# A change to a kernel

A Trainium2 kernel in raw Bass. Each change is traced through the code before it is run; then its result is given, and at the end why.

## The inputs

From the reference program:

~~~python
D_MODEL = 1024
BATCH = 1
SEQ = 256
DEPTH = 1
DEC_BATCH = 8
DEC_SEQ = 1
PAST_LEN = 2048
PAGE_SIZE = 128
EPS = 1e-6
GDN_HEADS = 8
GDN_DK = 128
GDN_DV = 128
CONV_W = 4
GDN_CHUNK = 64
MLA_HEADS = 8
Q_LORA = 512
KV_LORA = 512
NOPE_DIM = 128
ROPE_DIM = 64
V_DIM = 128
ROPE_THETA = 10000.0
Q_BLOCK = 128
MLA_SCALE = (NOPE_DIM + ROPE_DIM) ** -0.5
D_FF = 4 * D_MODEL
QKV_WIDTH = GDN_HEADS * (2 * GDN_DK + GDN_DV)
Z_WIDTH = GDN_HEADS * GDN_DV
LATENT_WIDTH = KV_LORA + ROPE_DIM
GATE_WIDTH = 2 * D_MODEL
OFF_Z = QKV_WIDTH
OFF_BETA = OFF_Z + Z_WIDTH
OFF_DECAY = OFF_BETA + GDN_HEADS
OFF_QDOWN = OFF_DECAY + GDN_HEADS
OFF_KVDOWN = OFF_QDOWN + Q_LORA
OFF_GATES = OFF_KVDOWN + LATENT_WIDTH
IN_WIDTH = OFF_GATES + GATE_WIDTH
IN_SPLITS = (OFF_Z, OFF_BETA, OFF_DECAY, OFF_QDOWN, OFF_KVDOWN, OFF_GATES)
kernel_name = 'hybrid_gdn_mla_gated_decoder_step'
~~~

The reference program's inputs, by name, type and shape:

~~~text
x_prompt: float32 [1, 256, 1024]
x_sample: float32 [8, 1, 1024]
cache_mla: float32 [1, 160, 128, 576]
state_gdn: float32 [1, 8, 8, 128, 128]
state_conv: float32 [1, 8, 3, 3072]
page_table: int32 [8, 16]
norm_mix: float32 [1, 1024]
w_in: float32 [1, 1024, 7248]
conv_w: float32 [1, 4, 3072]
a_log: float32 [1, 8]
dt_bias: float32 [1, 8]
gdn_norm: float32 [1, 128]
q_a_norm: float32 [1, 512]
w_uq: float32 [1, 512, 1536]
kv_a_norm: float32 [1, 512]
w_uk: float32 [1, 512, 1024]
w_uv: float32 [1, 512, 1024]
q_norm_nope: float32 [1, 128]
q_norm_rope: float32 [1, 64]
k_norm_nope: float32 [1, 128]
k_norm_rope: float32 [1, 64]
w_ya: float32 [1, 1024, 1024]
w_yb: float32 [1, 1024, 1024]
w_o: float32 [1, 1024, 1024]
norm_mlp: float32 [1, 1024]
w_up: float32 [1, 1024, 4096]
w_down: float32 [1, 4096, 1024]
~~~

## The kernel

This version passes the check below. Parts that the changes do not touch are left out, as marked.

~~~python
from contextlib import ExitStack
import numpy as np
import concourse.bass as bass
from concourse import mybir
F32 = mybir.dt.float32
F32R = mybir.dt.float32r
I32 = mybir.dt.int32
U16 = mybir.dt.uint16
ALU = mybir.AluOpType
ACT = mybir.ActivationFunctionType
AX = mybir.AxisListType.X
RMAX = bass.bass_isa.ReduceOp.max
P = 128
# ... lines 14 to 22 left out
ROPE = 64
LW = LAT + ROPE
# ... lines 25 to 27 left out
NT = NS * PAGES
NG = NT // 4
RING = 12
# ... lines 31 to 45 left out
C_ID, C_BD, C_ROT, C_ONE = _col(P), _col(P), _col(P), _col(P)
# ... lines 47 to 60 left out
def constants():
# ... lines 62 to 67 left out
    inv = np.power(np.float32(10000.0), -np.arange(0, ROPE, 2, dtype=np.float32) / np.float32(ROPE)).astype(np.float32)
# ... lines 69 to 131 left out
def build(nc, I, O):
    C_in, ctx = I["consts"], ExitStack()
    with ctx:
        sems = {}
        def S(name):
            if name not in sems:
                sems[name] = ctx.enter_context(nc.semaphore(name))
            return sems[name]
        taken = {}
        def place(name, shape, dt, off):
            off = (off + 31) // 32 * 32
            n = int(np.prod(shape[1:])) * 4
            taken[name] = (off, off + n)
            with ExitStack() as scope:
                if off:
                    scope.enter_context(nc.sbuf_tensor(f"below_{name}", [P, off // 4], F32))
                buffer = scope.enter_context(nc.sbuf_tensor(name, shape, dt))
            return buffer, off + n
# ... lines 150 to 225 left out
        assert e <= taken["nrow"][0]
        e = e2
        rtmp, e = place("rtmp", [P, 2, T], F32, e)
        nmask, e = place("nmask", [P, 16, NS], F32, e)
        rmask, e = place("rmask", [P, 8, NS], F32, e)
        assert e <= taken["sq"][1]
        at = C_BD.start * 4
        mall, e = place("mall", [P, NG, H], F32, at)
        assert e <= C_ROT.stop * 4
        lall, e = place("lall", [P, NG, H], F32, C_COS.start * 4)
        wall, e = place("wall", [P, NG, H], F32, e)
        assert e <= C_SIN.stop * 4
        mfin, e = place("mfin", [P, 3, NS, H], F32, C_NEG.start * 4)
        lfin, e = place("lfin", [P, 2, NS, H], F32, e)
        assert e <= C_NEG.stop * 4
        rwh, e = place("rwh", [64, T], F32R, C_NEG.start * 4)
        assert e <= C_NEG.stop * 4
        lrl, e = place("lrl", [P, T], F32R, taken["krT"][0] + 4 * T)
        lr, e = place("lr", [P, 2, T], F32, taken["krT"][0])
        assert e <= taken["decay_raw"][1]
        o = ATT
        clat, o = place("clat", [P, RING, LAT], F32, o)
        crope, o = place("crope", [P, RING, ROPE], F32, o)
        cTr, o = place("cTr", [P, 4, 512], F32, o)
        cTh, o = place("cTh", [P, 2, 4, P], F32R, o)
        cTl, o = place("cTl", [P, 2, 4, P], F32R, o)
# ... lines 252 to 258 stand in the diff
        kss, o = place("kss", [P, 2, 4, H], F32, o)
        rk, o = place("rk", [P, 2, 4, H], F32, o)
# ... lines 261 to 267 stand in the diff
        dm, o = place("dm", [P, 2, H], F32, o)
        alpha, o = place("alpha", [P, 2, H], F32, o)
        asel, o = place("asel", [P, 1 + H], F32, o)
        gate, o = place("gate", [1, 1], F32, o)
        qeffl, _ = place("qeffl", [P, NS, 4, H], F32R, taken["prows"][0])
        olat, _ = place("olat", [P, NS, 4, H], F32, taken["prows"][0])
        onew, _ = place("onew", [P, NS, 4, H], F32, taken["rpT"][0])
        oseq, _ = place("oseq", [P, 4, H, NS], F32, taken["onew"][0])
        TOP = 212800
        assert o <= taken["ukT01"][0], o
        oT, o = place("oT", [P, H, T], F32, WTS)
        braw, o = place("braw", [P, 2, KC, P], F32, o)
        bwh, o = place("bwh", [P, KC, P], F32R, o)
        bwl, o = place("bwl", [P, KC, P], F32R, o)
        rwl, _ = place("rwl", [64, T], F32R, o)
        rw, o = place("rw", [64, T], F32, o)
        bg, o = place("bg", [P, 2, 64], F32, o)
        colb, o = place("colb", [P, 2, 2, 2], F32, o)
        col2, o = place("col2", [P, 8], F32, o)
        qkv, o = place("qkv", [P, 6, T], F32, o)
        eg, o = place("eg", [P, 2, T], F32, o)
        st, o = place("st", [P, 2, P], F32, o)
        dt_, o = place("dt_", [P, 4, CH], F32, o)
        lT, o = place("lT", [P, 4, CH], F32, o)
        kd, o = place("kd", [P, 4, CH], F32, o)
        vt, o = place("vt", [P, 4, CH], F32, o)
        sst, o = place("sst", [P, NS, 2, P], F32, o)
# ... lines 295 to 343 left out
        ps = ctx.enter_context(nc.psum_tensor("ps", [P, 8, 512], F32))
# ... lines 345 to 383 left out
        B_TR, B_ROPE, B_PAIR, B_ROWS = 3, 4, 5, 7
        KG = [(slice(0, 384), 0, 3, False), (slice(384, 768), 3, 3, False), (slice(768, 1024), 6, 2, True)]
        trp = ps[:, B_TR, :].rearrange("p (c n) -> p c n", c=4)
        def sum_bank(gg):
            return ps[:, B_TR if gg < NG - 2 else B_ROWS, :]
        def latent_bank(s_):
            return sum_bank(4 * s_ + 3).rearrange("p (c n) -> p c n", c=4)
        def rope_scores_of(gg):
            return ps[:, B_ROPE, 256 + 32 * (gg % 2):288 + 32 * (gg % 2)].rearrange("p (t h) -> p t h", h=H)
# ... lines 393 to 396 left out
        def wait(eng, name, value):
            if not isinstance(value, int) or value > 0:
                eng.wait_ge(S(name), value)
        block = ctx.enter_context(nc.Block())
        @block.sync
        def _(sp):
# ... lines 403 to 411 left out
                    sp.dma_start(consts[:, C_COS.start:], C_in[:, C_COS.start:]).then_inc(S("tables_landed"), 16)
                    sp.dma_start(ab[32:40, 0:1], I["a_log"].rearrange("l h -> h l")).then_inc(S("ab_landed"), 16)
                    sp.dma_start(ab[32:40, 1:2], I["dt_bias"].rearrange("l h -> h l")).then_inc(S("ab_landed"), 16)
                    sp.dma_start(ptab[:], I["page_table"].rearrange("b g -> (b g)").rearrange("(o n) -> o n", o=1)).then_inc(S("ptab_landed"), 16)
                if n >= 4:
                    sp.wait_ge(S("w_hi"), n - 3)
                    sp.wait_ge(S("w_lo"), n - 3)
                for at, src in parts:
                    dst = wraw[:, n % 4, at]
                    if isinstance(at, int):
                        dst = dst.rearrange("p (h e) -> p h e", h=src.shape[1])
                    sp.dma_start(dst, src).then_inc(S(f"w_landed{n % 4}"), 16)
            sp.wait_ge(S("chunk_done"), 4 * 3)
            for c in range(2):
                sp.dma_start(ukf[c][:], wuk[:, c, :]).then_inc(S("ukf_landed"), 16)
            sp.wait_ge(S("left_lo"), 4)
            sp.dma_start(ukf[2][:], wuk[:, 2, :]).then_inc(S("ukf_landed"), 16)
            sp.wait_ge(S("w_hi"), 8)
            sp.wait_ge(S("w_lo"), 8)
            sp.dma_start(ukf[3][:], wuk[:, 3, :]).then_inc(S("ukf_landed"), 16)
            sp.wait_ge(S("ptab_landed"), 16)
            def page(u, n):
                pg = sp.value_load(ptab[0:1, bass.ds(n, 1)] if not isinstance(n, int) else ptab[0:1, n:n + 1], min_val=0, max_val=I["cache_mla"].shape[1] - 1)
                rows_ = I["cache_mla"][0][bass.ds(pg, 1), :, :].rearrange("o p n -> p (o n)")
                sp.dma_start(clat[:, u, :], rows_[:, 0:LAT]).then_inc(S(f"page_landed{u}"), 16)
                sp.dma_start(crope[:, u, :], rows_[:, LAT:LW]).then_inc(S(f"page_landed{u}"), 16)
            def turn(n):
# ... lines 439 to 444 stand in the diff
                    sp.wait_ge(S("w_lo"), 9 + n // 4)
                page(n, n)
            def pair_weights(jj):
                b, j = divmod(jj, 6)
                if jj >= 2:
                    sp.wait_ge(S("bw_lo"), jj - 1)
                c0 = P * chunk_column(b, j)
                sp.dma_start(braw[:, jj % 2], win[:, :, c0:c0 + P]).then_inc(S(f"bw_landed{jj % 2}"), 16)
            def pair_columns(x, b):
                return x.rearrange("a (t n) -> a t n", t=3)[:, :, 2 * P * b:2 * P * b + 2 * P]
            def pair_rows_in(b):
                if b >= 1:
                    sp.wait_ge(S("a_read"), a_count(f"out3_{b - 1}"))
                sp.dma_start(scrow[:].rearrange("r (t c) n -> r t (c n)", t=3), pair_columns(I["state_conv"][0].rearrange("b w n -> (b w) n"), b)).then_inc(S("scrow_landed"), 16)
            def pair_loads(b, k):
                if k % 2 == 1 and k < 12 and 6 * b + k // 2 + 3 < 6 * HP:
                    pair_weights(6 * b + k // 2 + 3)
                if k == 2:
                    if b >= 1:
                        sp.wait_ge(S("gdn_out"), 16 * 9 * b)
                    for s_ in range(NS):
                        sp.dma_start(sst[:, s_], I["state_gdn"][0, s_, 2 * b:2 * b + 2].rearrange("h k v -> k h v")).then_inc(S("sst_landed"), 16)
                if k == 12:
                    sp.wait_ge(S("b_read"), b_count(f"rwB_{b}"))
                    sp.dma_start(pair_columns(O["conv_prompt"][0, 0], b), crow[0:3].rearrange("r (t c) n -> r t (c n)", t=3)).then_inc(S("conv_out"), 16)
                    sp.dma_start(pair_columns(O["conv_sample"][0, :, CONVW - 2, :], b), crow[3:11].rearrange("r (t c) n -> r t (c n)", t=3)).then_inc(S("conv_out"), 16)
                if k == 40:
# ... lines 472 to 484 left out
                    sp.wait_ge(S("w_hi"), NP + i - 1)
                    sp.wait_ge(S("w_lo"), NP + i - 1)
                sp.dma_start(wraw2[:, i % 2], win[:, 4 * (i % 2):4 * (i % 2) + 4, z_columns(i):z_columns(i) + 512]).then_inc(S(f"z_landed{i % 2}"), 16)
            def front_loads(i):
                if i == 2:
                    sp.wait_ge(S("qrs_ready"), 1)
                    sp.dma_start(qr64[0:64, :, :], qr[64:128, :, TP:T]).then_inc(S("qr64_landed"), 16)
                    sp.dma_start(qr64[64:128, :, :], qr[0:64, :, TP:T]).then_inc(S("qr64_landed"), 16)
                if i == F_NOPE + 6:
                    sp.wait_ge(S("b_read"), b_count("row5"))
                    for t in range(2):
                        sp.dma_start(O["rows_prompt"][0, 0, P * t:P * t + P, :], ltok[t][:]).then_inc(S("rows_out"), 16)
                    sp.dma_start(O["rows_sample"][0, :, 0, :], ltok[2][0:NS, :]).then_inc(S("rows_out"), 16)
                if i == F_END - 1:
                    sp.wait_ge(S("rows_out"), 48)
                    sp.wait_ge(S("a_read"), a_count(f"pv{H - 1}"))
                    for jj in range(2):
                        pair_weights(jj)
                    pair_rows_in(0)
                if i == B_START - 1:
                    pair_weights(2)
            sp.dma_start(O["conv_sample"][0, :, 0:CONVW - 2, :], I["state_conv"][0, :, 1:CONVW - 1, :]).then_inc(S("conv_shift"), 16)
            for i in range(2 * NT):
                n = (i - 3) // 2 + RING - 8
                if i % 8 == 3 and i >= 16 and n < NT:
                    sp.wait_ge(S("pv_used"), i // 8 - 1)
                    for m in range(n, n + 4):
# ... lines 512 to 517 stand in the diff
                    pair_loads(b, k)
                if i == B_START + HP * B_SLOTS + 1:
                    z_load(0)
                    z_load(1)
                if i == 2 * NT - 3:
                    z_load(2)
                    z_load(3)
            sp.wait_ge(S("group_done"), 3 * NT)
            sp.dma_start(wuvf[:], wuv).then_inc(S("wuvf_landed"), 16)
            for i in range(4, NZ):
                z_load(i)
            def load(ns, r, src):
                sp.wait_ge(S("w_hi"), ns - 3 + 4 * r)
                sp.wait_ge(S("w_lo"), ns - 3 + 4 * r)
                sp.dma_start(wraw2[:, (ns - NM) % 4], src).then_inc(S(f"w_landed{(ns - NM) % 4}"), 16)
            def load_body(ns, r, w, col):
                for u in range(4):
                    load(ns + u, r, w[:, 4 * (u % 2):4 * (u % 2) + 4, bass.ds(col + 512 * (u // 2), 512)])
            for u in range(4):
                if u < 2:
                    sp.wait_ge(S("w_lo"), NM - 1 + u)
                    sp.wait_ge(S("w_hi"), NM - 1 + u)
                else:
                    sp.wait_ge(S("chunk_done"), 4 * (NM - 3 + u))
                sp.dma_start(wraw2[:, u], wya[:, 4 * (u % 2):4 * (u % 2) + 4, 512 * (u // 2):512 * (u // 2) + 512]).then_inc(S(f"w_landed{u}"), 16)
            load_body(NM, 1, wyb, 0)
            load_body(NM, 2, wo, 0)
# ... lines 545 to 569 left out
        def _(g):
# ... lines 571 to 591 left out
            def group(gg, y):
                g.wait_ge(S("ms_ready"), gg + 1)
                nc.gpsimd.tensor_tensor(rk[:, y], kss[:, y], mhalf[:], ALU.pow).then_inc(S("rk_ready"), 1)
                g.wait_ge(S("s_ready"), gg + 1)
                nc.gpsimd.tensor_tensor(gate[:], mhalf[0:1, 0, 0:1], mhalf[0:1, 0, 0:1], ALU.add)
                nc.gpsimd.partition_all_reduce(smax[:].rearrange("p t h -> p (t h)"), ssc[:, y].rearrange("p t h -> p (t h)"), P, RMAX).then_inc(S("smax_ready"), 1)
            for gg in range(NG):
                group(gg, gg % 2)
        @block.scalar
        def _(act):
# ... lines 602 to 613 left out
            def hi(n):
# ... lines 615 to 618 left out
                nc.scalar.activation(hi_of(n), wraw[:, n % 4], ACT.Copy).then_inc(S("w_hi"), 1)
# ... lines 620 to 624 left out
            def drain(n, j, q, dst):
                act.wait_ge(S("chunk_done"), 4 * n + j + 1)
                nc.scalar.activation(dst, ps[:, q % 4, 0:T], ACT.Copy).then_inc(S("acc_act"), 1)
            def weigh_banks(n, q0, x, c0, col):
                for j in range(4):
# ... lines 630 to 634 left out
                    nc.scalar.activation(x[:, j, :], b_, ACT.Copy, scale=par[:, col + j:col + j + 1]).then_inc(S("acc_act"), 1)
            def x_chunk(c):
                act.wait_ge(S("xT_done"), c + 1)
                nc.scalar.activation(xT[:, c, :], ps[:, XBANK[c], 0:T], ACT.Copy).then_inc(S("x_odd"), 1)
            def x_high(half):
                act.wait_ge(S("x_made"), half + 1)
                nc.scalar.activation(Ah[:, 4 * half:4 * half + 4, :], xn[:, 4 * half:4 * half + 4, :], ACT.Copy).then_inc(S("left_hi"), 1)
# ... lines 642 to 661 left out
            nc.scalar.activation(ch[:], kv[:], ACT.Copy).then_inc(S("left_hi"), 1)
# ... lines 663 to 674 left out
            nc.scalar.activation(qdh[:], qd[:], ACT.Copy).then_inc(S("left_hi"), 1)
# ... lines 676 to 700 left out
            act.wait_ge(S("chunk_done"), 4 * NF)
            for h in range(0, H, 2):
                act.wait_ge(S("ukT_done"), h + 1)
                nc.scalar.activation(ukT[h], ps[:, 4 + h % 4, :], ACT.Copy).then_inc(S("ukT_act"), 1)
            def turned_page(n):
                if n < 2:
                    act.wait_ge(S("tr_done"), n + 1)
                    nc.scalar.activation(cTr[:, :, tokens(n)], trp, ACT.Copy).then_inc(S("ct_raw"), 1)
                else:
                    act.wait_ge(S("tr_landed"), 16 * (n - 1))
                    if n == 4:
                        act.wait_ge(S("first_scores"), 1)
                    nc.scalar.activation(cTr[:, :, tokens(n)].bitcast(U16).rearrange("p c (t x) -> p x c t", x=2), turned[:, n % 2].bitcast(U16).rearrange("p (x c t) -> p x c t", x=2, c=4), ACT.Copy).then_inc(S("ct_raw"), 1)
                act.wait_ge(S("ct_raw"), n + 1)
                wait(act, "group_done", 3 * (n - 1))
                nc.scalar.activation(cTh[:, n % 2], cTr[:, :, tokens(n)], ACT.Copy).then_inc(S("ct_hi"), 1)
            def squares(n, j):
                k, (_, h0, count, scored) = 3 * n + j, KG[j]
                act.wait_ge(S("group_done"), k + 1)
                if j == 0 and n % 4 == 0:
                    wait(act, "rk_ready", n // 4 - 1)
                    wait(act, "s_half", n // 4 - 1)
                wait(act, "ksq_ready", k)
                if scored and n >= 4:
                    nc.scalar.activation(sparts[:, n // 4 % 2, n % 4, :], ps[:, k % 3, P * count:P * count + H], ACT.Copy)
                for h in range(count):
# ... lines 727 to 735 stand in the diff
                wait(act, "lall_done", gg - 1)
                if gg % 4:
                    wait(act, "acc_done", gg - 1)
                    nc.scalar.activation(alpha[:, gg % 2], dm[:, gg % 2], ACT.Exp)
                nc.scalar.activation(pst[:, gg % 2, :, 0:8], ssc[:, gg % 2], ACT.Exp).then_inc(S("pst_ready"), 1)
            def pair_high(jj):
                act.wait_ge(S(f"bw_landed{jj % 2}"), 16 * (jj // 2 + 1))
                if jj >= 1:
                    act.wait_ge(S("a_done"), a_count(f"p{(jj - 1) % 6}_{(jj - 1) // 6}"))
                nc.scalar.activation(bwh[:], braw[:, jj % 2], ACT.Copy).then_inc(S("bw_hi"), 1)
            def decay_steps(i):
                if i == 0:
                    act.wait_ge(S("rows_out"), 48)
                    act.wait_ge(S("a_read"), a_count(f"pv{H - 1}"))
                    act.wait_ge(S("ab_landed"), 32)
                    nc.scalar.activation(ab[32:40, 2:3], ab[32:40, 0:1], ACT.Exp).then_inc(S("decay_act"), 1)
                    act.wait_ge(S("nabs_ready"), 1)
                    nc.scalar.activation(gw[32:40, 3], gw[32:40, 2], ACT.Exp).then_inc(S("decay_act"), 1)
                if i == 1:
                    act.wait_ge(S("decay_act"), 2)
                    nc.scalar.activation(gw[32:40, 4], gw[32:40, 3], ACT.Ln, bias=1.0).then_inc(S("decay_act"), 1)
                if i == 2:
                    act.wait_ge(S("rw_clear"), 1)
                    nc.scalar.activation(rw[0:8, :], decay_raw[0:8, :], ACT.Sigmoid).then_inc(S("decay_act"), 1)
                if i == 3:
                    pair_high(0)
# ... lines 762 to 764 left out
            def front_act(i):
                if F_NOPE <= i < F_NOPE + 6:
                    k = i - F_NOPE
                    rows_, c0, n_ = P if k < 4 else NS, LAT * (k % 2), LAT if k % 2 == 0 else ROPE
                    nc.scalar.activation(ltok[k // 2][0:rows_, c0:c0 + n_], rows_out(f"row{k}")[0:rows_, 0:n_], ACT.Copy).then_inc(S("b_read"), 1)
# ... lines 770 to 776 left out
                if 1 <= h < H + 1:
                    g_ = h - 1
                    act.wait_ge(S("inv_ready"), g_ + 1)
                    nc.scalar.activation(pr[:, g_ % 3, 0:128], pr[:, g_ % 3, 0:128], ACT.Copy, scale=ls[:, g_, 0:1])
                    nc.scalar.activation(pr[:, g_ % 3, 128:384], pr[:, g_ % 3, 128:384], ACT.Copy, scale=ls[:, g_, 1:2]).then_inc(S("p_ready"), 1)
                if 2 <= h < H + 2:
# ... lines 783 to 785 left out
                    nc.scalar.activation(pT[:, g_ % 2, :], rows_out(f"pt{g_}")[:, 0:384], ACT.Copy).then_inc(S("b_read"), 1)
            def pair_act(b, k):
                if k < 12 and k % 2 == 0 and 6 * b + k // 2 + 1 < 6 * HP:
                    pair_high(6 * b + k // 2 + 1)
                if k == 1:
                    nc.scalar.activation(csT[:].rearrange("p c n -> p (c n)"), rows_out(f"cs_{b}")[:, 0:144], ACT.Copy).then_inc(S("b_read"), 1)
                if k == 7:
                    nc.scalar.activation(crow[:, 0:4].rearrange("r c n -> r (c n)"), rows_out(f"rwA_{b}")[0:11, 0:512], ACT.Copy).then_inc(S("b_read"), 1)
                if k == 11:
                    nc.scalar.activation(crow[:, 4:6].rearrange("r c n -> r (c n)"), rows_out(f"rwB_{b}")[0:11, 0:256], ACT.Copy).then_inc(S("b_read"), 1)
# ... lines 796 to 813 left out
                if k == 16:
                    bank = rows_out(f"vt_{b}")
                    for w in range(4):
                        i = nc.scalar.activation(vt[:, w, :], bank[:, CH * w:CH * w + CH], ACT.Copy, scale=bg[:, w % 2, 2 * b + w // 2:2 * b + w // 2 + 1])
                    i.then_inc(S("b_read"), 1)
                if k == 20:
                    act.wait_ge(S("decay_exp"), 3 * b + 2)
                    bank = rows_out(f"kt_{b}")
                    for w in range(4):
                        i = nc.scalar.activation(kd[:, w, :], bank[:, CH * w:CH * w + CH], ACT.Copy, scale=colb[:, 1, w % 2, w // 2:w // 2 + 1])
                    i.then_inc(S("b_read"), 1)
                if k == 25:
                    bank = rows_out(f"krow_{b}")
                    nc.scalar.activation(kst[:], bank[0:96, 0:P], ACT.Copy)
                    nc.scalar.activation(kraw[32:64], bank[32:64, 0:P], ACT.Copy).then_inc(S("b_read"), 1)
                if k == 27:
                    bank = rows_out(f"urow_{b}")
                    nc.scalar.activation(ust[:], bank[0:96, 0:P], ACT.Copy)
                    nc.scalar.activation(kraw[64:96], bank[64:96, 0:P], ACT.Copy).then_inc(S("b_read"), 1)
# ... lines 833 to 839 left out
            def z_high(i):
# ... lines 841 to 844 left out
                nc.scalar.activation(wh2[:, ns % 2], wraw2[:, i % 2], ACT.Copy).then_inc(S("w_hi"), 1)
# ... lines 846 to 873 left out
            exps(NG - 1)
# ... lines 875 to 884 left out
            nc.scalar.activation(prows[:, 0:256], ps[:, 6, 0:256], ACT.Copy).then_inc(S("yb_rows"), 1)
# ... lines 886 to 888 left out
            nc.scalar.activation(Bh[:], oT[:], ACT.Copy).then_inc(S("ya_hi"), 1)
# ... lines 890 to 893 left out
            def hi_at(ns, r):
                act.wait_ge(S(f"w_landed{(ns - NM) % 4}"), landed_later(ns, r))
                act.wait_ge(S("chunk_done"), 4 * (ns - 1) + 16 * r)
                nc.scalar.activation(wh2[:, ns % 2], wraw2[:, (ns - NM) % 4], ACT.Copy).then_inc(S("w_hi"), 1)
# ... lines 898 to 900 left out
            nc.scalar.activation(Ah[:], yb[:], ACT.Copy).then_inc(S("yb_hi"), 1)
# ... lines 902 to 933 left out
            nc.scalar.activation(ytok[:, 1, 512:1024], ps[:, y_bank(4)], ACT.Copy).then_inc(S("y_act"), 1)
        @block.vector
        def _(v):
# ... lines 937 to 1028 left out
            rsqrt("kr_sum", rsq[:, 1], 1.0 / ROPE, 4, eps=xeps[:])
            V.scalar_tensor_tensor(krT[:], krT[:], par[:, PR_KR:PR_KR + 1], rsq[:, 1], ALU.mult, ALU.mult).then_inc(S("kr_ready"), 1)
            lo(8)
            v.wait_ge(S("kr_ready"), 1)
            v.wait_ge(S("side_done"), side("kr_rot"))
            v.wait_ge(S("tables_landed"), 16)
            V.tensor_tensor(rsq[:, 0], ps[:, 4 + (side("kr_rot") - 1) % 4, 0:T], consts[:, C_SIN], ALU.mult).then_inc(S("side_read"), 1)
            link(V.tensor_tensor(krT[:], krT[:], consts[:, C_COS], ALU.mult))
            v.wait_ge(S("side_read"), side("kr_rot"))
            V.tensor_tensor(krT[:], krT[:], rsq[:, 0], ALU.add).then_inc(S("kr_ready"), 1)
            lo(9)
            lo(10)
            for j in range(2):
                acc(9, 2 * j + 1, 28 + j, vtok[:, j, 0:512])
            v.wait_ge(S("kr_ready"), 2)
            rsqrt("rows", nrow[:], consts[:, C_RIN], 5, consts[:, C_RSC], "rows_rstd")
            v.wait_ge(S("rows_rstd"), 1)
            rows_of = consts[:, C_ID].rearrange("p (q r) -> p q r", q=4)
            V.tensor_tensor(nmask[:].rearrange("p (r q) s -> p r q s", r=4), nrow[:, TP:T].unsqueeze(1).unsqueeze(1).to_broadcast([P, 4, 4, NS]),
                            rows_of[:, :, 0:4].rearrange("p q r -> p r q").unsqueeze(3).to_broadcast([P, 4, 4, NS]), ALU.mult)
            V.tensor_tensor(rmask[:].rearrange("p (q r) s -> p q r s", q=4), nrow[:, TP:T].unsqueeze(1).unsqueeze(1).to_broadcast([P, 4, 2, NS]),
                            rows_of[:, :, 4:6].unsqueeze(3).to_broadcast([P, 4, 2, NS]), ALU.mult).then_inc(S("heads_spread"), 1)
            for j in range(2):
                acc(10, 2 * j + 1, 30 + j, vtok[:, j, 512:1024])
            v.wait_ge(S("chunk_done"), 4 * NF)
            for h in range(1, H, 2):
                v.wait_ge(S("ukT_done"), h + 1)
                V.tensor_copy(ukT[h], ps[:, 4 + h % 4, :]).then_inc(S("ukT_dve"), 1)
            v.wait_ge(S("pool_clear"), 4)
            def split_planes(n):
# ... lines 1059 to 1064 stand in the diff
                V.tensor_tensor(cTl[:, n % 2], cTr[:, :, tokens(n)], cTh[:, n % 2].bitcast(F32), ALU.subtract).then_inc(S("ct_lo"), 1)
            def first_parts():
                v.wait_ge(S("first_scores"), 1)
                V.tensor_copy(sparts[:, 0], ps[:, B_ROPE, 384:416].rearrange("p (t h) -> p t h", h=H)).then_inc(S("first_parts"), 1)
            def query_slot(s_):
                wait(v, "group_done", 48 * s_)
                V.tensor_copy(ukh[:, :, D:D + H], qeffh[:, s_])
                V.tensor_copy(ukl[:, :, D:D + H], qeffl[:, s_]).then_inc(S("slot_ready"), 1)
            def scaled(gg):
                y = gg % 2
                if gg == 0:
                    v.wait_ge(S("first_parts"), 1)
                v.wait_ge(S("rk_ready"), gg + 1)
                V.tensor_tensor(ssc[:, y], sparts[:, y], rk[:, y], ALU.mult).then_inc(S("s_half"), 1)
                v.wait_ge(S("s_half"), gg + 1)
                v.wait_ge(S("rope_scored"), gg + 1)
                V.tensor_tensor(ssc[:, y], rope_scores_of(gg), ssc[:, y], ALU.add).then_inc(S("s_ready"), 1)
            def maxima(gg):
                y = gg % 2
                v.wait_ge(S("smax_ready"), gg + 1)
                m = mall[:, gg:gg + 1, :].rearrange("p o h -> p (o h)")
                r = V.tensor_reduce(m, smax[:].rearrange("p t h -> p h t"), AX, ALU.max)
                if gg % 4:
                    last = mall[:, gg - 1:gg, :].rearrange("p o h -> p (o h)")
                    link(r)
                    r = V.tensor_tensor(m, m, last, ALU.max)
                r.then_inc(S("mall_ready"), 1)
# ... lines 1092 to 1098 left out
            def accumulate(gg):
# ... lines 1100 to 1104 left out
                else:
                    v.wait_ge(S("pv_used"), gg + 1)
                    wait(v, "pvt_done", gg // 4)
# ... lines 1108 to 1269 left out
            def pair_dve(b, k):
# ... lines 1271 to 1413 left out
                if k == 35:
                    V.tensor_copy(oT[:, heads, 0:CH], two("o0")).then_inc(S("a_read"), 1)
                    wait(v, "gdn_out", 16 * (9 * b - 8))
# ... lines 1417 to 1438 left out
                    V.tensor_scalar(lr[0:64, 0], bank("osr")[0:64, 0:T], 1.0 / P, EPS, ALU.mult, ALU.add).then_inc(S("a_read"), 1)
                if k == 44:
                    newton(64, 2 * b + 2, 1.0, "row_rstd")
                if k == 46:
                    for hh in range(2):
                        V.scalar_tensor_tensor(oT[:, 2 * b + hh, :], oT[:, 2 * b + hh, :], par[:, PR_GDN:PR_GDN + 1], bank(f"ob{hh}")[:, 0:T], ALU.mult, ALU.mult).then_inc(S("a_read"), 1)
            def z_low(i):
                ns = NP + i
                v.wait_ge(S("w_hi"), ns + 1)
                if i >= 2:
                    v.wait_ge(S("chunk_done"), 4 * (ns - 1))
                V.tensor_tensor(zl[:, i % 2], wraw2[:, i % 2], wh2[:, ns % 2].bitcast(F32), ALU.subtract).then_inc(S("w_lo"), 1)
            def z_out(g):
                for j in range(4):
                    v.wait_ge(S("chunk_done"), 4 * (NP + 2 * g + 1) + j + 1)
                    V.tensor_tensor(zg[:, 4 * g + j, :], ps[:, j, 0:T], rx[:], ALU.mult).then_inc(S("acc_read"), 1)
            def beside(i):
                b, k = pair_slot(i)
                if i < F_END:
                    front_dve(i)
                elif i < B_START:
                    decay_steps(i - F_END)
                elif b is not None:
                    pair_dve(b, k)
                elif i == 2 * NT - 7:
                    z_low(0)
                elif i == 2 * NT - 5:
# ... lines 1466 to 1471 stand in the diff
                if n + 1 < NT:
                    split_lo(n + 1)
                if n and n % 16 == 0:
                    query_slot(n // 16)
                if n == 4:
                    first_parts()
                if t == 1 and g >= 1:
                    scaled(g - 1)
                if t == 1 and g >= 2:
                    probabilities(g - 2)
                    accumulate(g - 2)
                if t == 3 and g >= 1:
                    maxima(g - 1)
# ... lines 1485 to 1490 stand in the diff
                    v.wait_ge(S("ksq_ready"), 3 * n + 3)
                    V.tensor_scalar(kss[:, g % 2], kss[:, g % 2], 1.0 / 128, EPS, ALU.mult, ALU.add).then_inc(S("ms_ready"), 1)
            def lo_at(ns, r):
                v.wait_ge(S("w_hi"), ns + 1 + 4 * r)
                V.tensor_tensor(wl2[:, ns % 2], wraw2[:, (ns - NM) % 4], wh2[:, ns % 2].bitcast(F32), ALU.subtract).then_inc(S("w_lo"), 1)
            scaled(NG - 1)
            probabilities(NG - 2)
            z_low(2)
            z_out(0)
            accumulate(NG - 2)
            maxima(NG - 1)
            sn = snew[:].rearrange("p (h s) -> p s h", s=NS)
            v.wait_ge(S("mall_ready"), NG)
            link(V.tensor_reduce(mfin[:, 0], mall[:].rearrange("p (s g) h -> p s h g", g=4), AX, ALU.max))
            link(V.tensor_tensor(mfin[:, 0], mfin[:, 0], sn, ALU.max))
            V.tensor_tensor(wall[:].rearrange("p (s g) h -> p s g h", g=4), mall[:].rearrange("p (s g) h -> p s g h", g=4),
                            mfin[:, 0].unsqueeze(2).to_broadcast([P, NS, 4, H]), ALU.subtract)
            V.tensor_tensor(mfin[:, 1], sn, mfin[:, 0], ALU.subtract).then_inc(S("closing"), 1)
            z_low(3)
            probabilities(NG - 1)
            v.wait_ge(S("lall_done"), NG)
            v.wait_ge(S("wall_ready"), 2)
            link(V.tensor_tensor(lall[:], lall[:], wall[:], ALU.mult))
            V.tensor_reduce(lfin[:, 0], lall[:].rearrange("p (s g) h -> p s h g", g=4), AX, ALU.add).then_inc(S("closing"), 1)
            z_low(4)
            accumulate(NG - 1)
# ... lines 1517 to 1641 left out
        def _(pe):
            mm = nc.tensor.matmul
            ident = consts[:, C_ID]
# ... lines 1645 to 1693 left out
            for c in range(KC):
                if c == 4:
                    pe.wait_ge(S("params_landed"), 16 * 12)
                    nc.tensor.transpose(begin("params")[:, 0:PR_ALL], prow[0:PR_ALL, :], ident[0:PR_ALL, 0:PR_ALL]).then_inc(S("side_done"), 1)
# ... lines 1698 to 1700 left out
                for t in range(2):
                    nc.tensor.transpose(b[:, 128 * t:128 * t + 128], xtok[:, t, 128 * c:128 * c + 128], ident)
                nc.tensor.transpose(b[:, TP:T], xtok[0:NS, 2, 128 * c:128 * c + 128], ident[0:NS, 0:NS]).then_inc(S("xT_done"), 1)
# ... lines 1704 to 1763 left out
            pe.wait_ge(S("ukf_landed"), 64)
            for h in range(H):
                if h >= 4:
                    pe.wait_ge(S("ukT_act" if h % 2 == 0 else "ukT_dve"), (h - 4) // 2 + 1)
                for c in range(4):
                    i = nc.tensor.transpose(ps[:, 4 + h % 4, 128 * c:128 * c + 128], ukf[c][:, 128 * h:128 * h + 128], ident)
                i.then_inc(S("ukT_done"), 1)
            pe.wait_ge(S("acc_read"), QP)
            def transposes(n):
                pe.wait_ge(S(f"page_landed{n}"), 32)
                wait(pe, "ct_raw", n)
                for c in range(4):
                    k = nc.tensor.transpose(trp[:, c, :], clat[:, n % RING, P * c:P * c + P], ident)
                k.then_inc(S("tr_done"), 1)
            def key_chunks(n, j, chunks):
                k, (cols, _, count, scored) = 3 * n + j, KG[j]
                if scored and n >= 4:
                    cols = slice(cols.start, cols.stop + H)
                    pe.wait_ge(S("slot_ready"), n // 16 + 1)
                out = ps[:, k % 3, 0:cols.stop - cols.start]
                if chunks[0] == 0:
                    pe.wait_ge(S("ct_lo"), n + 1)
                    wait(pe, "ksq_ready", k - 2)
                for c in chunks:
                    mm(out, cTh[:, n % 2, c], ukh[:, c, cols], start=c == 0, stop=False)
                    mm(out, cTh[:, n % 2, c], ukl[:, c, cols], start=False, stop=False)
# ... lines 1790 to 1806 stand in the diff
                k.then_inc(S("rope_scored"), 1)
            def first_scores():
                pe.wait_ge(S("ct_raw"), 4)
                pe.wait_ge(S("qeff_ready"), 1)
                for t in range(4):
                    for c in range(4):
                        k = mm(ps[:, B_ROPE, 384 + H * t:384 + H * t + H], cTr[:, c, tokens(t)], qeff[:, 0, c, :], start=c == 0, stop=c == 3)
                k.then_inc(S("first_scores"), 1)
            def weigh(gg):
                pe.wait_ge(S("pst_ready"), gg + 1)
                if gg >= NG - 2:
                    pe.wait_ge(S("b_read"), len(SIDE_B))
                wait(pe, "acc_done", gg)
                wait(pe, "accT_ready", gg // 4)
                for t in range(4):
                    k = mm(sum_bank(gg)[32 * t:32 * t + 32], pst[:, gg % 2, t, :], clat[:, (4 * gg + t) % RING, :], start=True, stop=True)
                k.then_inc(S("pv_used"), 1)
            def latent_columns(s_):
                pe.wait_ge(S("acc_done"), 4 * s_ + 4)
                for c in range(4):
                    k = nc.tensor.transpose(latent_bank(s_)[:, c, :], lacc[:, P * c:P * c + P], ident)
                k.then_inc(S("pvt_done"), 1)
            def begin_a(name):
                k = SIDE_A.index(name)
                if k >= 2:
                    pe.wait_ge(S("a_read"), k - 1)
                return ps[:, B_PAIR + k % 2]
            def begin_b(name):
                wait(pe, "b_read", SIDE_B.index(name))
# ... lines 1836 to 1844 left out
            def pair_pe(b, k):
# ... lines 1846 to 1867 left out
                if k == 1:
                    pe.wait_ge(S("scrow_landed"), 16 * (b + 1))
                    p_ = begin_b(f"cs_{b}")
                    for c in range(6):
                        i = nc.tensor.transpose(p_[:, 24 * c:24 * c + 24], scrow[:, c, :], ident[0:24, 0:24])
                    b_done(i)
                if k in (7, 11):
# ... lines 1875 to 1877 left out
                    for m, c in enumerate(cs):
                        i = nc.tensor.transpose(p_[0:11, P * m:P * m + P], tail[:, c, :], ident)
# ... lines 1880 to 1891 left out
                if k == 16:
                    pe.wait_ge(S("silu_done"), 3 * b + 2)
                    p_ = begin_b(f"vt_{b}")
                    for w in range(4):
                        i = nc.tensor.transpose(p_[:, CH * w:CH * w + CH], chunk(4, w), ident)
# ... lines 1897 to 1905 left out
                if k == 20:
                    p_ = begin_b(f"kt_{b}")
                    for w in range(4):
                        i = nc.tensor.transpose(p_[:, CH * w:CH * w + CH], chunk(2, w), ident)
# ... lines 1910 to 1918 left out
                if k == 21:
                    read("kk")
                    read("kqs")
                    four("kqsT", 4, lambda out, w: nc.tensor.transpose(out, X_[:, w, :], ident))
# ... lines 1923 to 1972 left out
                if k == 25:
                    b_done(nc.tensor.transpose(begin_b(f"krow_{b}")[0:96, 0:P], ksrc[:].rearrange("p r c -> p (r c)"), ident))
                if k == 27:
                    pe.wait_ge(S("sample_ready"), 4 * b + 3)
                    b_done(nc.tensor.transpose(begin_b(f"urow_{b}")[0:96, 0:P], usrc[:].rearrange("p r c -> p (r c)"), ident))
# ... lines 1978 to 2016 left out
            def front_pe(i):
# ... lines 2018 to 2047 left out
                if i == 4:
                    pe.wait_ge(S("a_read"), a_count("qrow1"))
                    for g in range(2):
                        p_ = begin_a(f"qcol{g}")
                        for c in range(4):
                            j = nc.tensor.transpose(p_[:, P * c:P * c + P], qrow[:, g, P * c:P * c + P], ident)
# ... lines 2054 to 2068 left out
                if F_NOPE <= i < F_NOPE + 6:
# ... lines 2070 to 2072 left out
                    if k % 2 == 0:
                        for c in range(4):
                            j = nc.tensor.transpose(p_[0:n_, 128 * c:128 * c + 128], kv[:, c, t0:t0 + n_], ident)
                    else:
                        j = nc.tensor.transpose(p_[0:n_, 0:ROPE], krT[0:ROPE, t0:t0 + n_], ident[0:ROPE, 0:ROPE])
# ... lines 2078 to 2088 left out
                if 2 <= h < H + 2:
                    pe.wait_ge(S("p_ready"), h - 1)
                    p_ = begin_b(f"pt{h - 2}")
                    for j in range(3):
                        k = nc.tensor.transpose(p_[:, 128 * j:128 * j + 128], pr[:, (h - 2) % 3, 128 * j:128 * j + 128], ident)
                    b_done(k)
                if h >= 3:
                    g_ = h - 3
                    pe.wait_ge(S("b_read"), b_count(f"pt{g_}"))
                    p_, hd = begin_a(f"pv{g_}"), slice(128 * g_, 128 * g_ + 128)
                    mm(p_[:, 0:128], vtok[:, 0, hd], pT[:, g_ % 2, 0:128], start=True, stop=True)
                    mm(p_[:, 128:256], vtok[:, 0, hd], pT[:, g_ % 2, 128:256], start=True, stop=False)
                    a_done(mm(p_[:, 128:256], vtok[:, 1, hd], pT[:, g_ % 2, 256:384], start=False, stop=True))
            def beside(i):
                b, k = pair_slot(i)
                if i < F_END:
                    front_pe(i)
                if i == B_START - 1:
                    pe.wait_ge(S("g_ready"), 1)
                    pe.wait_ge(S("decay_act"), 4)
                    p_ = begin_a("bg")
                    for n in range(2):
                        j = nc.tensor.transpose(p_[:, 64 * n:64 * n + 64], rw[:, CH * n:CH * n + CH], ident[0:64, 0:64])
                    a_done(j)
                if b is not None:
                    pair_pe(b, k)
            transposes(0)
            for n in range(NT):
                g, t = n // 4, n % 4
                if t == 3:
                    rope_scores(g)
                if n == 3:
                    first_scores()
                if n == 0:
# ... lines 2123 to 2130 stand in the diff
                if t == 2 and g >= 2 and g % 4 == 1:
                    latent_columns(g // 4 - 1)
                beside(2 * n + 1)
                key_chunks(n, 1, (1, 2, 3))
                key_chunks(n, 2, (0, 1, 2, 3))
            def z_unit(i, mh, ml):
                ns = NP + i
                pe.wait_ge(S("w_lo"), ns + 1)
                for j in ((3, 0, 1, 2) if i == 0 else range(4)):
                    if i == 0 and j == 3:
                        pe.wait_ge(S("acc_done"), NG - 2)
                    elif i == 0:
                        pe.wait_ge(S("ksq_ready"), 3 * (NT - 1) + j + 1)
                    if i >= 2 and i % 2 == 0:
                        pe.wait_ge(S("acc_read"), QP + 4 * (i // 2 - 1) + j + 1)
                    out = ps[:, j, 0:T]
                    for kc in range(4):
                        w_hi, w_lo = wh2[:, ns % 2, kc, 128 * j:128 * j + 128], zl[:, i % 2, kc, 128 * j:128 * j + 128]
                        mm(out, w_hi, mh[:, kc, :], start=i % 2 == 0 and kc == 0, stop=False)
                        mm(out, w_hi, ml[:, kc, :], start=False, stop=False)
                        k = mm(out, w_lo, mh[:, kc, :], start=False, stop=i % 2 == 1 and kc == 3)
                    k.then_inc(S("chunk_done"), 1)
            def lsum():
                pe.wait_ge(S("closing"), 2)
                pe.wait_ge(S("a_read"), len(SIDE_A))
                mm(ps[:, 5, 0:64], ones, lfin[:, 0].rearrange("p s h -> p (s h)"), start=True, stop=True).then_inc(S("lsum_done"), 1)
            def sample_values():
# ... lines 2158 to 2166 left out
            def sample_value_columns():
                pe.wait_ge(S("yb_rows"), 1)
                for g in range(2):
                    k = nc.tensor.transpose(ps[:, 7, P * g:P * g + P], prows[:, P * g:P * g + P], ident)
                k.then_inc(S("yb_part"), 1)
            for i in range(NZ):
                ks = slice(4 * (i % 2), 4 * (i % 2) + 4)
                z_unit(i, Ah[:, ks], Al[:, ks])
                if i == 0:
                    weigh(NG - 2)
                if i == 2:
                    weigh(NG - 1)
# ... lines 2179 to 2224 left out
            def y_turned(half_):
                if half_ == 1:
                    pe.wait_ge(S("c_read"), 1 + 3)
                for c in range(4):
                    pe.wait_ge(S("acc_read"), QM + 60 if half_ == 0 else QM + 60 + c + 1)
                    for t in range(3):
                        k6, n_ = 3 * half_ + t, P if t < 2 else NS
                        k = nc.tensor.transpose(ps[0:n_, y_bank(k6), 128 * c:128 * c + 128], xT[:, 4 * half_ + c, CH * t:CH * t + n_], ident)
# ... lines 2233 to 2255 left out
    I = {n: nc.dram_tensor(n, a.shape, mybir.dt.from_np(a.dtype), kind="ExternalInput").ap() for n, a in arrays.items()}
# ... lines 2257 to 2260 left out
~~~

## The check

Each version is built for the chip and then run in the instruction-level simulator with its race detector on. The run must end, and the outputs must be finite and agree with the reference within bounds. A version can fail by a data race, a semaphore race, a deadlock, NaN or inf, wrong values, a read of memory that it has not written, or a refusal by the build. The simulator fills memory that was never written with NaN and refuses most reads of bytes that still belong to an earlier tile. The race detector takes semaphore waits and drains, with what follows from them, as order. Queue order serves between TensorE's matmuls and transposes, except in the row-tile case below; on another engine it does not order a compute instruction's write after an earlier compute instruction's read, whatever the distance. It also counts as data races, when nothing orders them, two engines on one PSUM bank and 32-partition quadrant, reads included; two matmuls from different row tiles of one tiling mode into one bank and quadrant; and two Pool instructions in which different Q7 cores both read or both write the same 16 partitions, the cores being counted from each operand's start partition. A wait on an engine's compute instruction covers its earlier compute instructions. Most reads of SBUF or PSUM bytes last written under another tensor's name are refused, padding included.

## Change 1, to the kernel above

~~~diff
--- before.py
+++ after.py
@@ -252,7 +252,7 @@
         wuvf, e = place("wuvf", [P, 4, D], F32, taken["cTr"][0])
         assert e == o
         rpT, o = place("rpT", [P, 2 * P], F32, o)
-        ksq, o = place("ksq", [P, 512], F32, o)
+        ksq, o = place("ksq", [P, 384], F32, o)
         planes, o = place("planes", [P, 512], F32, o)
         turned, o = place("turned", [P, 2, 512], F32, o)
         pst, o = place("pst", [P, 2, 4, 32], F32, o)
@@ -261,7 +261,9 @@
         ssc, o = place("ssc", [P, 2, 4, H], F32, o)
         smax, o = place("smax", [P, 4, H], F32, o)
         mhalf, o = place("mhalf", [P, 4, H], F32, o)
-        prows, o = place("prows", [P, 512], F32, o)
+        prows, o = place("prows", [P, 256], F32, o)
+        rplanes, o = place("rplanes", [P, 4 * ROPE], F32, o)
+        rturned, o = place("rturned", [P, 4 * ROPE], F32, o)
         sparts, o = place("sparts", [P, 2, 4, H], F32, o)
         lacc, o = place("lacc", [P, 512], F32, o)
         accT, o = place("accT", [P, NS, 4, H], F32, o)
@@ -439,6 +441,10 @@
                 sp.wait_ge(S("planes_ready"), n - 1)
                 wait(sp, "ct_raw", n - 1)
                 sp.dma_start(turned[:, n % 2].bitcast(U16).rearrange("p (x n) -> p x n", n=P), planes[:].bitcast(U16), transpose=True).then_inc(S("tr_landed"), 16)
+            def rope_turn(gg):
+                sp.wait_ge(S("rplanes_ready"), gg + 1)
+                wait(sp, "rope_ready", gg)
+                sp.dma_start(rturned[:].bitcast(U16).rearrange("p (x n) -> p x n", n=P), rplanes[:].bitcast(U16), transpose=True).then_inc(S("rope_turned"), 16)
             for n in range(RING):
                 if n % 4 == 0:
                     sp.wait_ge(S("w_hi"), 9 + n // 4)
@@ -512,6 +518,8 @@
                         page(m % RING, m)
                 if i % 2 == 0 and i // 2 + 2 < NT:
                     turn(i // 2 + 2)
+                if i % 8 == 0:
+                    rope_turn(i // 8)
                 front_loads(i)
                 b, k = pair_slot(i)
                 if b is not None:
@@ -727,9 +735,9 @@
                     i = nc.scalar.activation(ksq[:, P * h:P * h + P], ps[:, k % 3, P * h:P * h + P], ACT.Square, accum_out=kss[:, n // 4 % 2, n % 4, h0 + h:h0 + h + 1])
                 i.then_inc(S("ksq_ready"), 1)
             def turned_rope(gg):
-                act.wait_ge(S("rope_done"), gg + 1)
+                act.wait_ge(S("rope_turned"), 16 * (gg + 1))
                 wait(act, "rope_scored", gg)
-                nc.scalar.activation(rpT[:], ps[:, B_ROPE, 0:2 * P], ACT.Copy).then_inc(S("rope_ready"), 1)
+                nc.scalar.activation(rpT[:].bitcast(U16).rearrange("p (m t x) -> p x m t", x=2, m=2), rturned[:].bitcast(U16).rearrange("p (x m t) -> p x m t", x=2, m=2), ACT.Copy).then_inc(S("rope_ready"), 1)
             def exps(gg):
                 act.wait_ge(S("sub_ready"), gg + 1)
                 wait(act, "pv_used", gg - 1)
@@ -1059,6 +1067,12 @@
                 v.wait_ge(S(f"page_landed{n % RING}"), 32 * (n // RING) + 32)
                 wait(v, "tr_landed", 16 * (n - 2))
                 V.tensor_copy(planes[:].bitcast(U16).rearrange("p (x l) -> p x l", x=2), clat[:, n % RING, :].bitcast(U16).rearrange("p (l x) -> p x l", x=2)).then_inc(S("planes_ready"), 1)
+            def split_rope(gg):
+                u0 = 4 * gg % RING
+                for u in range(u0, u0 + 4):
+                    v.wait_ge(S(f"page_landed{u}"), 32 * (4 * gg // RING) + 32)
+                wait(v, "rope_turned", 16 * gg)
+                V.tensor_copy(rplanes[:].bitcast(U16).rearrange("p (x l) -> p x l", x=2), crope[:, u0:u0 + 4, :].rearrange("p u l -> p (u l)").bitcast(U16).rearrange("p (l x) -> p x l", x=2)).then_inc(S("rplanes_ready"), 1)
             def split_lo(n):
                 v.wait_ge(S("ct_hi"), n + 1)
                 wait(v, "group_done", 3 * (n - 1))
@@ -1466,6 +1480,7 @@
                     z_low(1)
             split_lo(0)
             split_planes(2)
+            split_rope(0)
             for n in range(NT):
                 g, t = n // 4, n % 4
                 beside(2 * n)
@@ -1485,6 +1500,8 @@
                 beside(2 * n + 1)
                 if n + 3 < NT:
                     split_planes(n + 3)
+                if t == 3 and g + 1 < NG:
+                    split_rope(g + 1)
                 if t == 2 and g >= 2 and g % 4 == 1:
                     latent_sum(g // 4 - 1)
                 if t == 3:
@@ -1790,17 +1807,10 @@
                     i = mm(out, cTl[:, n % 2, c], ukh[:, c, cols], start=False, stop=c == 3)
                 if chunks[-1] == 3:
                     i.then_inc(S("group_done"), 1)
-            def rope_columns(gg):
-                for u in range(4 * gg, 4 * gg + 4):
-                    pe.wait_ge(S(f"page_landed{u % RING}"), 32 * (u // RING) + 32)
-                wait(pe, "s_ready", gg)
-                for m in range(2):
-                    u = (4 * gg + 2 * m) % RING
-                    k = nc.tensor.transpose(ps[:, B_ROPE, P * m:P * m + P], crope[:, u:u + 2, :].rearrange("p u n -> p (u n)"), ident)
-                k.then_inc(S("rope_done"), 1)
             def rope_scores(gg):
                 pe.wait_ge(S("rope_ready"), gg + 1)
                 pe.wait_ge(S("qeff_ready"), 1)
+                wait(pe, "s_ready", gg - 1)
                 for m in range(2):
                     out = rope_scores_of(gg)[:, 2 * m:2 * m + 2, :].rearrange("p t h -> p (t h)")
                     k = mm(out, rpT[:, P * m:P * m + P], qrope[:, gg // 4, :], start=True, stop=True)
@@ -2123,8 +2133,6 @@
                     transposes(1)
                 if t == 1 and g >= 2:
                     weigh(g - 2)
-                if t == 2:
-                    rope_columns(g)
                 beside(2 * n)
                 key_chunks(n, 0, (0, 1, 2, 3))
                 key_chunks(n, 1, (0,))
~~~

### Trace

1. The diff, hunk by hunk:
   - `ksq` goes from 512 to 384 words.
   - `prows` goes from 512 to 256 words. `rplanes` and `rturned` are added, 256 words each.
   - SP gains `rope_turn(gg)`, which waits on `rplanes_ready` and `rope_ready` and increments `rope_turned` by 16.
   - The SP loop calls `rope_turn(i // 8)` when `i % 8 == 0`.
   - ACT `turned_rope` reads `rturned` instead of PSUM bank 4 and waits on `rope_turned`.
   - DVE gains `split_rope`, called with 0 before the loop and with `g + 1` at t == 3.
   - PE loses `rope_columns`, with its `page_landed` and `s_ready >= gg` waits. `rope_scores` gains `wait(pe, "s_ready", gg - 1)`.

2. Sizes. NS = 8 and 16 pages give NT = 128 and NG = 32. `squares` writes `ksq[:, P*h:P*h+P]` with count at most 3, so it ends at 384. `prows` is used at `0:256` and by two 128-column transposes. `qeffl` and `olat` alias it with 8·4·8 = 256 words, an exact fit. `onew` and `oseq` lie on `rpT`, also 256 words. The net growth is -128 - 256 + 512 = 128 words, or 512 bytes. The guard is `assert o <= taken["ukT01"][0]`; its bases are left out, so no total can be formed.

3. Does the layout reproduce the old `rpT`? `rplanes` as U16 is (x, l), with x the half-word and l = 64·page + d in 0..255. The transposing DMA cuts 512 U16 columns into four blocks of 128. Block 2x + m holds half x of l = 128m + p. `rturned` is read as `(x m t)`, and `rpT` is written as `(m t x)`, both viewed as `p x m t`, shape [128, 2, 2, 128]. So `rpT[p, 128m + t]` is element 128m + p of token t, as the PE transpose of two pages gave. U16 through fp32 is exact. Values agree.

4. Legality. The DMA transpose is issued from SP, has a 2-byte dtype, 128 partitions and an SBUF destination. `place` rounds offsets to 32 bytes. The Trainium skill (DMA: Bandwidth & Descriptors) warns that two transposing streams in flight corrupt each other, but it counts all the transposes issued from SP as one stream, and `turn` is issued there too. ACT and DVE touch SBUF only. `rplanes` and `rturned` are written whole under their own names before any read.

5. New hand-offs. For gg = 0, `split_rope(0)` waits `page_landed0..3 >= 32`, SP waits `rplanes_ready >= 1`, and ACT waits `rope_turned >= 16`. For gg = 3, u0 = 0 and the wait is 32·1 + 32 = 64. For gg = 31, u0 = 124 % 12 = 4 and the wait is 32·10 + 32 = 352. WAR on `rplanes`: `wait(v, "rope_turned", 16 * gg)`. WAR on `rturned`: `wait(sp, "rope_ready", gg)`. WAR on `rpT`: `wait(act, "rope_scored", gg)`. Each `rope_turned` DMA is issued after ACT met the previous count, so no wait can be met by mixed increments.

6. Is `crope` overwritten under `split_rope`? Pages 4g+4.. load at i = 8g+3 after `pv_used >= g - 1`, which means `weigh(g-2)`. That follows `pst_ready`, the probabilities, `s_ready(g-2)`, `rope_scored`, `rope_ready`, `rope_turned`, and so `rplanes_ready` of `split_rope(g-2)`. Ordered.

7. The removed `page_landed` waits on PE also covered `weigh`'s reads of `clat`. Now `split_rope(gg)` waits for all four pages on DVE, and `rope_ready` carries that to PE before `weigh(gg)`. Closed.

8. Deadlock? `split_rope(g+1)` at n = 4g+3 needs pages up to 4g+7. They load at i = 8g+3 after `weigh(g-2)`, which PE reaches at n = 4g+1. `split_planes(4g+6)`, just before it, already needs the same batch. SP at i = 8g needs `split_rope(g)` from DVE n = 4g-1 and `turned_rope(g-1)`, which PE itself needs at n = 4g-1. DVE's own wait is for `rope_turn` eight SP slots earlier. The ACT loop is left out, but `turned_rope(g-1)` has to precede PE's page 4g-1. No cycle shows.

9. PSUM bank 4. `rope_scores(gg)` writes half gg % 2, and DVE `scaled(gg-1)` reads the other half of the same bank. The Trainium skill (PSUM — Partial Sum Buffer) has the hazard per bank and quadrant, not per address. `s_ready >= gg - 1` covers only `scaled(gg-2)`, whereas the removed wait covered `scaled(gg-1)`. What orders that one?
   - For g >= 2: at n = 4g+1, DVE runs `scaled(g-1)` and then `probabilities(g-2)`. `exps(g-2)` waits `sub_ready >= g-1` and raises `pst_ready` to g-1. PE takes that in `weigh(g-2)` at n = 4g+1, before `rope_scores(g)` at n = 4g+3. A wait on a DVE instruction covers earlier ones, so this is ordered through g = 31.
   - For g = 1: `scaled(0)` runs at DVE n = 5, after `split_lo(6)`. PE reaches `rope_scores(1)` at the top of n = 7, with `ct_lo >= 7` from `split_lo(6)`, too early. `wait(pe, "s_ready", 0)` is empty, and no `weigh` has run.

10. The remaining path for g = 1 is the side work. DVE runs `beside(11)` after `scaled(0)`; PE runs `beside(12)` and `beside(13)` before `rope_scores(1)`. `begin_a` waits `a_read >= k - 1`, a ring of two banks, and every printed `a_read` increment is on DVE. A front unit per slot would bind PE at slot 13 to DVE's slot 11, which follows `scaled(0)`. The front's slot numbers and most of `front_pe` are left out, so this neither closes nor fails on the printed lines.

11. Other users of bank 4. The `ukT` copies of bank 4 are by ACT, before `rope_ready`. `first_parts` at DVE n = 4 precedes `split_lo(6)`, whose `ct_lo` PE holds before `rope_scores(1)`. ACT no longer reads the bank. These close.

12. Weighing. Layout, SBUF hand-offs, recycling and progress hold. The riskiest access is PE's write in `rope_scores` beside DVE's read in `scaled`. From group 2 on, `weigh`'s `pe.wait_ge(S("pst_ready"), gg + 1)` closes it. At group 1 it hangs on the two-deep `begin_a` ring in left-out slots, which probably runs there. A pass is the slightly likelier forecast, with a PSUM bank race at group 1 as the main alternative and a space refusal behind it.

Verdict before the run: it passes the check (chance of passing: 57 in 100).

### Result

The version failed with a data race.

~~~text
PsumBankConflict: PSUM bank conflict (core 0): PE WRITE(ps) and the earlier DVE READ(ps) both use PSUM bank 4, partitions 0-31, and nothing orders them: the earlier instruction is DVE instruction #231 and engine PE is only synchronized with DVE instructions through #229.
Prior Instruction I-7673 : DVE TensorTensor wait:S[rope_scored]>=3 out=[dt.float32@ssc_set:[[64, 128], [1, 32]]] in=[dt.float32@ps_set+2304:[[4096, 128], [1, 32]], dt.float32@ssc_set:[[64, 128], [1, 32]]] op=AluOpType.add  update:S[s_ready]++1
Current Instruction I-12514 :  PE Matmult wait:S[s_ready]>=2 out=[dt.float32@ps_set+2336:[[4096, 128], [1, 16]]] in=[dt.float32@qrope_set:[[128, 128], [1, 16]], dt.float32@rpT_set:[[256, 128], [1, 128]]] start_tensor_calc=True stop_tensor_calc=True tile_size=(128, 128) tile_position=(0, 0) 
~~~

## Trying a fix

The PE write at ps+2336 is column 288 of bank 4, the odd half, and its `S[s_ready]>=2` makes it `rope_scores(3)`. The DVE read #231, at ps+2304 with `rope_scored>=3`, is the add of `scaled(2)`, which makes `s_ready` 3. The halves differ, but the bank and quadrant are shared. PE knows DVE only through #229, so the `pst_ready` path that step 9 trusts from group 2 on does not cover this add; likely the left-out `sub_ready` increment precedes `scaled(2)`. The change removed `rope_columns` with its wait for `gg` and gave `rope_scores` only `gg - 1`. The repair must cover `scaled(gg - 1)` at the write itself, so the count becomes `gg`. That also closes group 1, whose printed wait is empty.

~~~diff
--- before.py
+++ after.py
@@ -1811,5 +1811,5 @@
                 pe.wait_ge(S("rope_ready"), gg + 1)
                 pe.wait_ge(S("qeff_ready"), 1)
-                wait(pe, "s_ready", gg - 1)
+                wait(pe, "s_ready", gg)
                 for m in range(2):
                     out = rope_scores_of(gg)[:, 2 * m:2 * m + 2, :].rearrange("p t h -> p (t h)")
~~~

With `s_ready >= gg`, every earlier `scaled` read of bank 4 precedes the PE write, at group 1 too. DVE runs `scaled(gg - 1)` at page 4gg + 1 and PE asks for it at page 4gg + 3; the original kernel asked one page earlier, so a cycle is unlikely. No space or other count changes. What remains is a second fault hidden behind the first, in the crossbar hand-offs or left-out lines. Chance of passing: 90 in 100.

The patched version passed the check.

The run confirms that waiting for `gg` orders the reported pair, under the simulator's check only; the patched version was not run on a chip. The patch cures the fault and keeps the whole change. It gives up the overlap of `scaled(gg - 1)` with the matmuls of `rope_scores(gg)`. Where `sub_ready` is raised stays a guess at left-out lines. No run showed that group 1 raced.

## Why change 1 failed

The rule, from the check and the Trainium skill's PSUM page: two engines on one bank and quadrant need ordering even on disjoint columns, reads included. Before the change, `rope_columns(gg)` waited `s_ready >= gg`, and PE reached it before `rope_scores(gg)`. A run on a chip could go wrong too: if the accesses overlap in time, the skill gives an error and mostly wrong data for the reader. That was not run.

The trace in hindsight. Step 9 found the right pair, rule and uncovered count, then closed every g >= 2 with "DVE runs `scaled(g-1)` and then `probabilities(g-2)`. `exps(g-2)` waits `sub_ready >= g-1`". It assumed that `probabilities` raises `sub_ready`; no printed line shows that. The message refutes the conclusion: PE has passed `weigh(1)` and still lacks the add of `scaled(2)`.

Likely the subtraction is signalled with `maxima(1)` at n = 11, before `scaled(2)` at n = 13. Printed hints are `probabilities(NG - 1)` standing directly before `v.wait_ge(S("lall_done"), NG)`, and `exps` waiting `lall_done >= gg - 1` before refilling `pst`. Both suit a `probabilities` that sums finished exponentials. PE's last tie to DVE is then likely `ct_lo >= 15` in `key_chunks(14, ...)`, from `split_lo(14)`, which DVE issues just before `scaled(2)`.

Steps 10 and 12 then put the remaining risk at group 1; the report is at group 3. Step 12 called the `pst_ready` wait the closing line, which the run contradicts. The left-out increment should have left step 9 open.

To carry over. When a change removes or lowers a semaphore wait that stood before an access to a PSUM bank, check that what remains still orders the other engine's earlier accesses to the same bank and quadrant, reads included and whatever the columns. A path through a semaphore whose increment is not printed leaves the question open.
